# A change to a kernel

A Trainium2 kernel in Tile for eight cores. Each change is traced through the code before it is run; then its result is given, and at the end why.

## The inputs

From the reference program:

~~~python
D_MODEL = 1024
BATCH = 1
SEQ = 1024
DEPTH = 1
MIX_WIDTH = D_MODEL
POOL_WIDTH = MIX_WIDTH // 2
POOL_WINDOWS = (2, 4, 8, 16)
N_POOL_GROUPS = len(POOL_WINDOWS)
POOL_GROUP_DIM = POOL_WIDTH // N_POOL_GROUPS
ATTN_WIDTH = MIX_WIDTH - POOL_WIDTH
HEAD_DIM = 64
N_Q_HEADS = ATTN_WIDTH // HEAD_DIM
N_KV_HEADS = 2
GQA_GROUP = N_Q_HEADS // N_KV_HEADS
WINDOW = 128
BLOCK = 128
N_BUCKETS = 32
MAX_EXACT = N_BUCKETS // 2
MAX_DISTANCE = 128
IN_WIDTH = POOL_WIDTH + N_Q_HEADS * HEAD_DIM + 2 * N_KV_HEADS * HEAD_DIM
D_FF = -(-(8 * D_MODEL) // (3 * 256)) * 256
EPS = 1e-6
NEG_INF = -1e30
kernel_name = "hybrid_pool_swa_sink_t5bias_block"
_drawn_inputs = setup_float32
def setup_float32(seed: int = 0) -> dict:
    key = jax.random.key(0)
    ks = jax.random.split(key, 16)
    f32 = jnp.float32
    def w(k, shape, fan_in):
        return jax.random.normal(k, shape, f32) * (fan_in ** -0.5)
    def gain(k, shape):
        return 1.0 + 0.05 * jax.random.normal(k, shape, f32)
    return {
        "x": jax.random.normal(ks[0], (BATCH, SEQ, D_MODEL), f32),
        "g_pre_mix": gain(ks[1], (DEPTH, D_MODEL)),
        "w_in": w(ks[2], (DEPTH, D_MODEL, IN_WIDTH), D_MODEL),
        "w_pool": w(ks[3], (DEPTH, N_POOL_GROUPS, POOL_GROUP_DIM, POOL_GROUP_DIM), POOL_GROUP_DIM),
        "pool_scale": 1.0 + 0.1 * jax.random.normal(ks[4], (DEPTH, POOL_WIDTH), f32),
        "rel_bias": 0.5 * jax.random.normal(ks[5], (N_BUCKETS, N_Q_HEADS), f32),
        "sinks": 0.5 * jax.random.normal(ks[6], (DEPTH, N_Q_HEADS), f32),
        "w_out": w(ks[7], (DEPTH, MIX_WIDTH, D_MODEL), MIX_WIDTH),
        "g_post_mix": gain(ks[8], (DEPTH, D_MODEL)),
        "g_pre_ffn": gain(ks[9], (DEPTH, D_MODEL)),
        "w_gate": w(ks[10], (DEPTH, D_MODEL, D_FF), D_MODEL),
        "w_up": w(ks[11], (DEPTH, D_MODEL, D_FF), D_MODEL),
        "w_down": w(ks[12], (DEPTH, D_FF, D_MODEL), D_FF),
        "g_post_ffn": gain(ks[13], (DEPTH, D_MODEL)),
    }
def setup_float32(seed=0):
    import zlib
    import numpy as np
    out = dict(_drawn_inputs(seed))
    spreads = {}
    factors = {'sinks': 8.0}
    for name, (base, spread) in spreads.items():
        noise = np.random.default_rng([zlib.crc32(name.encode()), seed]).standard_normal(out[name].shape)
        drawn = base * np.exp(spread * noise) if base else spread * noise
        out[name] = __import__('jax').numpy.asarray(drawn.astype(out[name].dtype))
    for name, factor in factors.items():
        out[name] = (out[name] * factor).astype(out[name].dtype)
    return out
def setup_inputs():
    return {k: jnp.asarray(v).astype(jnp.bfloat16) for k, v in setup_float32(0).items()}
~~~

## The kernel

This version passes the check below.

~~~python
import math
import ml_dtypes
import numpy as np
import concourse.bass as bass
import concourse.tile as tile
from concourse import mybir
from concourse.libnrt import (
    PhysicalAddress,
    get_dma_mask_from_physical,
    logical_to_physical_core_id,
)
BF = mybir.dt.bfloat16
F32 = mybir.dt.float32
ALU = mybir.AluOpType
ACTF = mybir.ActivationFunctionType
ET = mybir.EngineType
NEG = -1e30
EPS = 1e-6
NF = 11
def input_shard_spec():
    return {
        "w_gate": (None, None, "hbm"),
        "w_up": (None, None, "hbm"),
        "w_down": (None, None, "hbm"),
    }
def _bucket_onehot():
    onehot = np.zeros((32, 128), np.float32)
    for n in range(128):
        if n < 16:
            b = n
        else:
            b = min(16 + int(math.log(n / 16.0) / math.log(8.0) * 16.0), 31)
        onehot[b, 127 - n] = 1.0
    return onehot.astype(ml_dtypes.bfloat16)
def _core_table():
    p = np.arange(128)[:, None]
    n = np.arange(128)[None, :]
    t = np.full((8, 128, 2, 128), 0.0, np.float32)
    t[:, :, 0, :] = np.where(n > 127 - p, 0.0, NEG)
    t[:, :, 1, :] = np.where(n <= 127 - p, 0.0, NEG)
    t[0, :, 0, :] = NEG
    return t.astype(ml_dtypes.bfloat16)
def _band_tables():
    cur = np.zeros((8, 128, 4, 128), np.float32)
    prev = np.zeros((8, 32, 4, 128), np.float32)
    n = np.arange(128)
    for r in range(8):
        for s in range(4):
            w = (2, 4, 8, 16)[s]
            cnt = np.minimum(n + 1, w) if r == 0 else np.full(128, w)
            lag = n[None, :] - n[:, None]
            cur[r, :, s, :] = ((lag >= 0) & (lag < w)) / cnt[None, :] - (lag == 0)
            if r:
                prev[r, :, s, :] = ((lag[96:] + 128) < w) / cnt[None, :]
    return cur.astype(ml_dtypes.bfloat16), prev.astype(ml_dtypes.bfloat16)
def kernel(tc, ins, outs):
    nc = tc.nc
    out = outs[0]
    c_onehot = nc.inline_tensor(_bucket_onehot(), name="c_onehot")
    c_core = nc.inline_tensor(_core_table(), name="c_core")
    cur, prev = _band_tables()
    c_band = nc.inline_tensor(cur, name="c_band")
    c_bandp = nc.inline_tensor(prev, name="c_bandp")
    c_id = nc.inline_tensor(
        np.stack([np.eye(128), np.eye(128)[::-1]], 1).astype(ml_dtypes.bfloat16),
        name="c_id",
    )
    d_rb = nc.dram_tensor("d_rb", [256, 8], BF)
    with (
        tc.sbuf_pool(name="sb", bufs=1) as sb,
        tc.sbuf_pool(name="wk", bufs=2) as wk,
        tc.psum_pool(name="pp", bufs=8) as pp,
        tc.manual_schedule(),
    ):
        _kernel(tc, nc, ins, out, sb, wk, pp, c_onehot, c_core, c_band, c_bandp, c_id, d_rb)
def _send(tc, cc, plan, sem, acquire=None, senders=lambda r: range(8) if r == 0 else ()):
    for arm in tc.SwitchCoreId([ET.Pool], n=512):
        rank = arm.logical % 8
        base = arm.logical - rank
        for tgt, o, i in plan(rank):
            phys = logical_to_physical_core_id(base + tgt, arm.node_id_4)
            pa = PhysicalAddress.from_phys(phys)
            mask = get_dma_mask_from_physical(arm.pa.phys, phys)
            cc.remote_dma(o, i, remote_sem=sem, pid=pa.pnc, routing_id=pa.rid,
                          dma_engine_mask=mask)
        if acquire is not None:
            total = 0
            for r in senders(rank):
                ps = logical_to_physical_core_id(base + r, arm.node_id_4)
                total += bin(get_dma_mask_from_physical(ps, arm.pa.phys)).count("1")
            if total:
                cc.wait_inc(sem, total, acquire=[acquire])
def _kernel(tc, nc, ins, out, sb, wk, pp, c_onehot, c_core, c_band, c_bandp, c_id, d_rb):
    x2d = ins["x"][0]
    win = ins["w_in"][0].rearrange("(c p) n -> p c n", p=128)
    def bank(nm):
        return pp.tile([128, 512], F32, name=nm, tag="ps")
    def after(ins_, on):
        tc.add_manual_dep(
            ins_.ins, on.ins.name,
            mybir.DependencyInfo(mybir.DependencyClass.Sync, mybir.DependencyReason.DATA),
            reason="paced load")
    h2T = sb.tile([128, 2, 8, 128], BF, name="h2T")
    x2o = sb.tile([128, 2, 512], BF, name="x2o")
    rxa = sb.tile([128, 2, NF, 128], BF, name="rxa")
    rxk = sb.tile([128, 3, 128], BF, name="rxk")
    rxu = sb.tile([128, 512], BF, name="rxu")
    rxs = sb.tile([128, 2, 1], F32, name="rxs")
    gat = sb.tile([128, 2, 4, 1024], BF, name="gat")
    ids = sb.tile([128, 2, 128], BF, name="ids")
    xt = sb.tile([128, 1024], BF, name="xt")
    wkv = sb.tile([128, 8, 256], BF, name="wkv")
    wq = sb.tile([128, 8, 512], BF, name="wq")
    wu = sb.tile([128, 8, 512], BF, name="wu")
    wout = sb.tile([128, 8, 1024], BF, name="wout")
    relb = sb.tile([32, 8], BF, name="relb")
    oneh = sb.tile([32, 128], BF, name="oneh")
    gr = sb.tile([8, 128], BF, name="gr")
    gr2 = sb.tile([12, 128], BF, name="gr2")
    snk = sb.tile([128, 8], BF, name="snk")
    cm = sb.tile([128, 2, 128], BF, name="cm")
    wpl = sb.tile([128, 4, 128], BF, name="wpl")
    gpm = sb.tile([128, 1024], BF, name="gpm")
    gpf = sb.tile([128, 512], BF, name="gpf")
    wg = sb.tile([128, 8, 1408], BF, name="wg")
    wup = sb.tile([128, 8, 1408], BF, name="wup")
    wdn = sb.tile([128, 2 * NF, 512], BF, name="wdn")
    wgv = ins["w_gate"][0].rearrange("(c p) n -> p c n", p=128)
    wuv = ins["w_up"][0].rearrange("(c p) n -> p c n", p=128)
    nc.scalar.dma_start(out=wpl[:], in_=ins["w_pool"][0].rearrange("g c d -> c g d"))
    nc.scalar.dma_start(out=relb[:], in_=ins["rel_bias"][:, :])
    nc.scalar.dma_start(out=oneh[:], in_=c_onehot[:])
    nc.scalar.dma_start(out=ids[:], in_=c_id[:])
    nc.scalar.dma_start(out=gr2[0:8, :], in_=ins["g_pre_ffn"][0].rearrange("(c p) -> c p", p=128))
    nc.scalar.dma_start(out=gr2[8:12, :], in_=ins["pool_scale"][0].rearrange("(c p) -> c p", p=128))
    s_pid = nc.sync.partition_id()
    s_tp = s_pid % 2
    row0 = nc.sync.snap(s_pid * 128)
    nc.sync.dma_start(out=xt[:], in_=x2d[bass.ds(row0, 128), :])
    nc.sync.dma_start(out=wkv[:], in_=win[:, :, 1024:1280])
    t_pid = nc.tensor.partition_id()
    t_tp = t_pid % 2
    aoff = [nc.tensor.snap(t_tp * (NF * 128)), nc.tensor.snap(t_tp * (-NF * 128) + NF * 128)]
    nc.gpsimd.dma_start(out=gr[:], in_=ins["g_pre_mix"][0].rearrange("(c p) -> c p", p=128))
    p_pid = nc.gpsimd.partition_id()
    nc.gpsimd.dma_start(out=snk[:], in_=ins["sinks"][:, :].to_broadcast([128, 8]))
    nc.gpsimd.dma_start(
        out=cm[:], in_=c_core[bass.ds(p_pid, 1)].rearrange("o p s n -> (o p) s n"))
    bandc = sb.tile([128, 4, 128], BF, name="bandc")
    bandp = sb.tile([128, 4, 128], BF, name="bandp")
    nc.gpsimd.dma_start(out=bandc[:], in_=c_band[bass.ds(p_pid, 1)].rearrange("o p s n -> (o p) s n"))
    nc.gpsimd.dma_start(
        out=bandp[96:128, :, :], in_=c_bandp[bass.ds(p_pid, 1)].rearrange("o p s n -> (o p) s n"))
    mhalf = sb.tile([128, 1], F32, name="mhalf")
    nc.vector.memset(mhalf[:], -0.5)
    ident, anti = ids[:, 0, :], ids[:, 1, :]
    warm = sb.tile([128, 1], F32, name="warm")
    nc.scalar.activation(warm[:], mhalf[:], ACTF.Exp)
    rps = bank("rps")
    wz = sb.tile([128, 512], BF, name="wz")
    nc.vector.memset(wz[:], 0.0)
    def warm_pe(n):
        wps = bank("wps")
        for _ in range(n):
            nc.tensor.matmul(wps[:], lhsT=wz[:, 0:128], rhs=wz[:], start=True, stop=True)
    warm_pe(3)
    nc.tensor.matmul(rps[:, 0:8], lhsT=oneh[:], rhs=relb[:], start=True, stop=True)
    rb = sb.tile([128, 8], BF, name="rb")
    nc.vector.tensor_copy(rb[:], rps[:, 0:8])
    last = []
    circ = sb.tile([128, 128, 8], BF, name="circ")
    bias1 = sb.tile([128, 8, 2, 128], BF, name="bias1")
    def load(o, i):
        d = nc.sync.dma_start(out=o, in_=i)
        if len(last) >= 3:
            after(d, last[-3])
        last.append(d)
        return d
    for j in range(2):
        nc.sync.dma_start(out=d_rb[128 * j:128 * j + 128, :], in_=rb[:])
    load(wq[:, :, 0:256], win[:, :, 512:768])
    nc.sync.dma_start(out=circ[:], in_=bass.AP(d_rb[:].tensor, 0, [[8, 128], [1, 1024]]))
    load(wu[:, 0:4, 0:256], win[:, 0:4, 0:256])
    wo = ins["w_out"][0]
    def loads1(dep):
        after(load(wu[:, 4:8, 0:256], win[:, 4:8, 0:256]), dep)
        load(wu[:, :, 256:512], win[:, :, 256:512])
        load(wq[:, :, 256:512], win[:, :, 768:1024])
        wo_load(2)
    def wo_load(j):
        return load(wout[:, 2 * j:2 * j + 2, :], wo[256 * j:256 * j + 256, :].rearrange("(c p) n -> p c n", p=128))
    def loads1b(dep):
        after(wo_load(0), dep)
        wo_load(1)
        wo_load(3)
        loads2()
    def loads2():
        load(gpm[:], ins["g_post_mix"][:, :].to_broadcast([128, 1024]))
        ffn_cols = [(a, a + 256 if a < 1280 else 1408) for a in range(0, 1408, 256)]
        ffn_pieces = []
        for a, b in ffn_cols:
            ffn_pieces += [(wg[:, :, a:b], wgv[:, :, a:b]), (wup[:, :, a:b], wuv[:, :, a:b])]
        for p in ffn_pieces:
            load(*p)
        for half in range(2):
            for a in range(0, NF, 4):
                b = min(a + 4, NF)
                r = (s_tp * 1408 if half == 0 else s_tp * -1408 + 1408) + a * 128
                load(wdn[:, half * NF + a:half * NF + b, :],
                     ins["w_down"][0][bass.ds(r, (b - a) * 128), :].rearrange("(c p) n -> p c n", p=128))
        load(gpf[:], ins["g_post_ffn"][:, bass.ds(s_tp * 512, 512)].to_broadcast([128, 512]))
    gkf = sb.tile([128, 20], F32, name="gkf")
    nsnk = sb.tile([128, 8], F32, name="nsnk")
    def rstd_of(early, late, nm):
        e = wk.tile([128, 1], F32, name=f"e_{nm}", tag="e_rstd", bufs=4)
        r = wk.tile([128, 1], F32, name=f"r_{nm}", tag="r_rstd", bufs=4)
        nc.gpsimd.tensor_scalar_add(e[:], early, EPS)
        nc.gpsimd.tensor_tensor(e[:], late, e[:], ALU.add)
        nc.gpsimd.tensor_tensor(r[:], e[:], mhalf[:], ALU.pow)
        return r
    def sumsq(ap, n, nm, eng="act"):
        junk = wk.tile([128, n], BF, name=f"j_{nm}", tag=f"junk_{eng}{n}")
        ms = wk.tile([128, 1], F32, name=f"ms_{nm}", tag="ms", bufs=8)
        if eng == "act":
            nc.scalar.activation(junk[:], ap, ACTF.Square, scale=1.0 / 32.0, accum_out=ms[:])
        else:
            nc.vector.scalar_tensor_tensor(junk[:], ap, 1.0 / 1024.0, ap, ALU.mult, ALU.mult,
                                           accum_out=ms[:])
        return ms
    def xsq():
        return [sumsq(xt[:, 0:512], 512, "xa"), sumsq(xt[:, 512:1024], 512, "xb", "dve")]
    def mkdiag(r, nm):
        diag = wk.tile([128, 128], BF, name=f"dg_{nm}", tag="diag")
        nc.vector.tensor_scalar_mul(diag[:], ident, r[:])
        return diag
    TPB = ((0, 1), (2, 3, 7), (4, 5, 6))
    def tp_pe(src, diag, nm):
        res = [bank(f"tp_{nm}{i}") for i in range(3)]
        for b, cs in enumerate(TPB):
            for j, c in enumerate(cs):
                nc.tensor.matmul(res[b][:, j * 128:(j + 1) * 128],
                                 lhsT=src[:, c * 128:(c + 1) * 128], rhs=diag[:],
                                 start=True, stop=True)
        return res
    def tp_ev(res, gsel, dst):
        for b in (0, 2):
            lo, n = TPB[b][0], len(TPB[b])
            nc.vector.tensor_tensor(
                dst[:, lo:lo + n, :], res[b][:, 0:n * 128].rearrange("p (c n) -> p c n", c=n),
                gkf[:, 8 * gsel + lo:8 * gsel + lo + n].unsqueeze(2).to_broadcast([128, n, 128]), ALU.mult)
        for j, c in enumerate(TPB[1]):
            nc.scalar.activation(dst[:, c, :], res[1][:, j * 128:(j + 1) * 128],
                                 ACTF.Copy, scale=gkf[:, 8 * gsel + c:8 * gsel + c + 1])
    hT = sb.tile([128, 8, 128], BF, name="hT")
    kvo = sb.tile([128, 3, 128], BF, name="kvo")
    qT = sb.tile([128, 4, 128], BF, name="qT")
    uN = sb.tile([128, 512], BF, name="uN")
    mixT = sb.tile([128, 8, 128], BF, name="mixT")
    def proj_q(v):
        qps = bank(f"qps{v}")
        for j in range(2):
            c = 2 * v + j
            for k in range(8):
                nc.tensor.matmul(qps[:, j * 128:(j + 1) * 128],
                                 lhsT=wq[:, k, c * 128:(c + 1) * 128],
                                 rhs=hT[:, k, :], start=(k == 0), stop=(k == 7))
        nc.scalar.activation(qT[:, 2 * v:2 * v + 2, :],
                             qps[:, 0:256].rearrange("p (a n) -> p a n", a=2), ACTF.Copy, scale=0.125)
    def proj_kv():
        kps, vps = bank("kps"), bank("vps")
        for k in range(8):
            nc.tensor.matmul(kps[:, 0:128], lhsT=wkv[:, k, 0:128], rhs=hT[:, k, :],
                             start=(k == 0), stop=(k == 7))
        for k in range(8):
            nc.tensor.matmul(vps[:, 0:128], lhsT=hT[:, k, :], rhs=wkv[:, k, 128:256],
                             start=(k == 0), stop=(k == 7))
        nc.scalar.copy(kvo[:, 0, :], kps[:, 0:128])
        nc.scalar.copy(kvo[64:128, 1, :], kps[0:64, 0:128])
        e = nc.scalar.copy(kvo[0:64, 1, :], kps[64:128, 0:128])
        nc.vector.tensor_copy(kvo[:, 2, :], vps[:, 0:128])
        _send(tc, cc, lambda r: [((r + 1) % 8, rxk[:], kvo[:])], cc.sems[8])
        return e
    def halo_wait(sem, dst):
        _send(tc, cc, lambda r: [], sem, acquire=dst, senders=lambda r: ((r - 1) % 8,))
    def proj_u(ups, j):
        for k in range(8):
            nc.tensor.matmul(ups[:, j * 256:(j + 1) * 256], lhsT=hT[:, k, :],
                             rhs=wu[:, k, j * 256:(j + 1) * 256], start=(k == 0), stop=(k == 7))
    def u_ev(ups, eng):
        e = eng(uN[:], ups[:])
        _send(tc, cc, lambda r: [((r + 1) % 8, rxu[96:128, :], uN[96:128, :])], cc.sems[12])
        return e
    def band_mm():
        bp = bank("bp")
        for s in range(4):
            nc.tensor.matmul(bp[:, s * 128:(s + 1) * 128], lhsT=rxu[96:128, s * 128:(s + 1) * 128],
                             rhs=bandp[96:128, s, :], start=True, stop=False)
            nc.tensor.matmul(bp[:, s * 128:(s + 1) * 128], lhsT=uN[:, s * 128:(s + 1) * 128],
                             rhs=bandc[:, s, :], start=False, stop=True)
        dT = wk.tile([128, 4, 128], BF, name="dT", tag="dT")
        nc.vector.tensor_copy(dT[:], bp[:].rearrange("p (s n) -> p s n", s=4))
        return dT
    def sc_args(i):
        kv, par = i // 2, i % 2
        return kv, par, slice(par * 64, (par + 1) * 64), kv ^ par
    def scores_own(i):
        kv, par, ps, ab = sc_args(i)
        res = bank(f"sps{i}")
        h0 = 4 * kv + par
        nc.tensor.matmul(res[:].rearrange("p (a n) -> p a n", a=2), lhsT=anti,
                         rhs=bias1[:, h0:h0 + 3:2, :, :].rearrange("p a k n -> p a (k n)"),
                         start=True, stop=False)
        for hp in range(2):
            nc.tensor.matmul(res[:, hp * 256 + 128:(hp + 1) * 256], lhsT=qT[ps, 2 * kv + hp, :],
                             rhs=kvo[ps, ab, :], start=False, stop=False)
        return res
    def scores_halo(i, res):
        kv, par, ps, ab = sc_args(i)
        for hp in range(2):
            nc.tensor.matmul(res[:, hp * 256:hp * 256 + 128], lhsT=qT[ps, 2 * kv + hp, :],
                             rhs=rxk[ps, ab, :], start=False, stop=(hp == 1))
    nsv = nsnk[:].rearrange("p (v h a) -> p v a h", h=2, a=2)
    class SM:
        pass
    def sm_new():
        o = SM()
        o.P = sb.tile([128, 8, 256], BF, name="P")
        o.m = sb.tile([128, 4, 2], F32, name="m")
        o.nm = sb.tile([128, 4, 2], F32, name="nm")
        o.es = sb.tile([128, 4, 2], F32, name="es")
        o.rs = sb.tile([128, 4, 2], F32, name="rs")
        o.PT = sb.tile([128, 4, 2, 2, 128], BF, name="PT")
        o.S = [None] * 4
        return o
    def sm_max(o, i):
        sl = o.S[i][:].rearrange("p (a n) -> p a n", a=2)
        sk = nsv[:, i // 2, i % 2, :]
        nc.vector.reduce_max(o.m[:, i, :], sl, axis=mybir.AxisListType.X)
        nc.vector.scalar_tensor_tensor(o.nm[:, i, :], o.m[:, i, :], -1.0, sk, ALU.mult, ALU.min)
        nc.gpsimd.tensor_sub(o.es[:, i, :], o.nm[:, i, :], sk)
    def sm_exp(o, i):
        for hp in range(2):
            nc.scalar.activation(o.P[:, 2 * i + hp, :], o.S[i][:, hp * 256:(hp + 1) * 256],
                                 ACTF.Exp, bias=o.nm[:, i, hp:hp + 1],
                                 accum_out=o.rs[:, i, hp:hp + 1])
        if i % 2:
            nc.scalar.activation(o.es[:, i - 1:i + 1, :], o.es[:, i - 1:i + 1, :], ACTF.Exp)
    def sm_fin(o, kv):
        rs = o.rs[:, 2 * kv:2 * kv + 2, :]
        nc.vector.tensor_add(rs, rs, o.es[:, 2 * kv:2 * kv + 2, :])
        nc.vector.reciprocal(rs, rs)
    def attn_pt(o, i, eng):
        pt = pp.tile([128, 2, 2, 128], BF, name=f"ptp{i}", tag="ps")
        for hp in range(2):
            for kb in range(2):
                nc.tensor.transpose(pt[:, kb, hp, :], o.P[:, 2 * i + hp, kb * 128:(kb + 1) * 128], ident)
        eng(o.PT[:, i], pt[:])
    mixN = sb.tile([128, 4, 2, 64], BF, name="mixN")
    def attn_pv(o, kv):
        po = pp.tile([128, 2, 2, 64], F32, name=f"po{kv}", tag="ps")
        for par in range(2):
            for hp in range(2):
                for kb in range(2):
                    nc.tensor.matmul(po[:, hp, par, :], lhsT=o.PT[:, 2 * kv + par, kb, hp, :],
                                     rhs=(rxk, kvo)[kb][:, 2, kv * 64:(kv + 1) * 64],
                                     start=(kb == 0), stop=(kb == 1))
        nc.vector.tensor_tensor(
            mixN[:, 2 * kv:2 * kv + 2, :, :], po[:],
            o.rs[:, 2 * kv:2 * kv + 2, :].rearrange("p a h -> p h a").unsqueeze(3).to_broadcast([128, 2, 2, 64]),
            ALU.mult)
    def mix_tp(kv, eng):
        tp = pp.tile([128, 2, 128], BF, name=f"mt{kv}", tag="ps")
        for c in range(2):
            nc.tensor.transpose(tp[:, c, :], mixN[:, 2 * kv + c, :, :].rearrange("p a n -> p (a n)"), ident)
        eng(mixT[:, 4 + 2 * kv:6 + 2 * kv, :], tp[:])
    def pool_mm(dT):
        mp = bank("mp")
        for s in range(4):
            nc.tensor.matmul(mp[:, s * 128:(s + 1) * 128], lhsT=wpl[:, s, :], rhs=dT[:, s, :],
                             start=True, stop=True)
        nc.vector.tensor_tensor(
            mixT[:, 0:4, :], mp[:].rearrange("p (s n) -> p s n", s=4),
            gkf[:, 16:20].unsqueeze(2).to_broadcast([128, 4, 128]), ALU.mult)
    mss = sb.tile([128, 2, 1], F32, name="mss")
    x2b = sb.tile([128, 1024], BF, name="x2b")
    aT = sb.tile([128, 2 * NF * 128], BF, name="aT")
    outb = sb.tile([128, 2, 512], BF, name="outb")
    def at_of(p):
        return aT[:, p * NF * 128:(p + 1) * NF * 128].rearrange("p (j n) -> p j n", n=128)
    def outproj(mx, ks):
        for hf in range(2):
            for k in ks:
                nc.tensor.matmul(mx[hf][:], lhsT=mixT[:, k, :], rhs=wout[:, k, hf * 512:(hf + 1) * 512],
                                 start=(k == 4), stop=(k == 7))
    def mid(mx):
        hs = [slice(0, 512), slice(512, 1024)]
        fg = sb.tile([128, 1024], F32, name="fg_m")
        ma = sumsq(mx[0][:], 512, "m0")
        mb = sumsq(mx[1][:], 512, "m1")
        nc.vector.tensor_tensor(fg[:, hs[0]], mx[0][:], gpm[:, hs[0]], ALU.mult)
        r = rstd_of(ma[:], mb[:], "m")
        nc.vector.tensor_tensor(fg[:, hs[1]], mx[1][:], gpm[:, hs[1]], ALU.mult)
        t = sb.tile([128, 512], BF, name="t_m")
        nc.scalar.activation(t[:], fg[:, hs[1]], ACTF.Copy, scale=r[:])
        nc.vector.scalar_tensor_tensor(x2b[:, hs[0]], fg[:, hs[0]], r[:], xt[:, hs[0]], ALU.mult, ALU.add)
        nc.vector.tensor_tensor(x2b[:, hs[1]], t[:], xt[:, hs[1]], ALU.add)
        ya = sumsq(x2b[:, hs[0]], 512, "y0")
        yb = sumsq(x2b[:, hs[1]], 512, "y1", "dve")
        return mkdiag(rstd_of(ya[:], yb[:], "y"), "y")
    def mid_tp(dg):
        tp_ev(tp_pe(x2b, dg, "y"), 1, h2T[:, 0, :, :])
        _send(tc, cc, lambda r: [(r ^ 1, h2T[:, 1, :, :], h2T[:, 0, :, :])], cc.sems[0])
        _send(tc, cc, lambda r: [(t, x2o[:, r % 2, :], x2b[:, (t % 2) * 512:(t % 2) * 512 + 512])
                                 for t in (r ^ 1, r)], cc.sems[1],
              acquire=x2o[:], senders=lambda r: (r, r ^ 1))
        cc.wait_inc(cc.sems[0], 16, acquire=[h2T[:, 1, :, :]])
    def ffn_up(b, lo, hi):
        for f0 in range(lo, hi, 2):
            nf = min(2, NF - f0)
            ps = pp.tile([128, 2, 2, 128], F32, name=f"gu{b}{f0}", tag="ps")
            for gu, w in ((0, wg), (1, wup)):
                for j in range(nf):
                    for k in range(8):
                        nc.tensor.matmul(ps[:, gu, j, :],
                                         lhsT=w[:, k, (f0 + j) * 128:(f0 + j + 1) * 128],
                                         rhs=h2T[:, b, k, :], start=(k == 0), stop=(k == 7))
            sg = wk.tile([128, 2, 128], F32, name=f"sg{b}{f0}", tag="sg", bufs=3)
            nc.scalar.activation(sg[:, 0:nf, :], ps[:, 0, 0:nf, :], ACTF.Silu)
            nc.vector.tensor_tensor(at_of(b)[:, f0:f0 + nf, :], sg[:, 0:nf, :], ps[:, 1, 0:nf, :], ALU.mult)
    def ffn_ship(p, lo, hi):
        sem = cc.sems[2 + 2 * p + (lo > 0)]
        _send(tc, cc, lambda r: [(r ^ 1, rxa[:, (r % 2) ^ p, lo:hi, :], at_of(p)[:, lo:hi, :])], sem)
        cc.wait_inc(sem, 16, acquire=[rxa[:, :, lo:hi, :]])
    def ffn_down(b, fp, lo, hi):
        own = aT[:, bass.ds(aoff[b], NF * 128)]
        for j in range(lo, hi):
            src = own[:, j * 128:(j + 1) * 128] if j < NF else rxa[:, b, j - NF, :]
            nc.tensor.matmul(fp[:], lhsT=src, rhs=wdn[:, j, :],
                             start=(j == 0), stop=(j == 2 * NF - 1))
    outv = out[0].rearrange("(s b p) d -> p b s d", b=2, p=128)
    def fin_a(b, fp):
        junk = wk.tile([128, 512], BF, name=f"j_o{b}", tag="junk_act512")
        nc.scalar.activation(junk[:], fp[:], ACTF.Square, scale=1.0 / 32.0, accum_out=mss[:, b, :])
        _send(tc, cc, lambda r: [(r ^ 1, rxs[:, b, :], mss[:, b, :])], cc.sems[6 + b])
        cc.wait_inc(cc.sems[6 + b], 16, acquire=[rxs[:, b, :]])
        fg = wk.tile([128, 512], F32, name=f"fg_o{b}", tag="fg_o")
        nc.vector.tensor_tensor(fg[:], fp[:], gpf[:], ALU.mult)
        return fg
    def fin_b(b, fg, pieces):
        r = rstd_of(mss[:, b, :], rxs[:, b, :], f"o{b}")
        n = 512 // pieces
        for i in range(pieces):
            s = slice(i * n, (i + 1) * n)
            nc.vector.scalar_tensor_tensor(outb[:, b, s], fg[:, s], r[:], x2o[:, b, s],
                                           ALU.mult, ALU.add)
            def plan(rk):
                sp, tp = rk // 2, rk % 2
                return [(0, gat[:, b, sp, tp * 512 + i * n:tp * 512 + (i + 1) * n], outb[:, b, s])]
            gv = gat[:, b, :, :].rearrange("p s (t i n) -> p s t i n", t=2, i=pieces)[:, :, :, i, :]
            ov = outv[:, b].rearrange("p s (t i n) -> p s t i n", t=2, i=pieces)[:, :, :, i, :]
            _send(tc, cc, plan, cc.sems[(9 if b == 0 else 10) + i], acquire=gv)
            with tc.If(s_pid == 0):
                if pieces == 1:
                    nc.sync.dma_start(out=outv[:, b], in_=gat[:, b, :, :])
                else:
                    for t in range(2):
                        nc.sync.dma_start(out=ov[:, :, t, :], in_=gv[:, :, t, :])
    V, A = nc.vector.tensor_copy, nc.scalar.copy
    q1 = xsq()
    r1 = rstd_of(q1[1][:], q1[0][:], "x1")
    with tc.collective(
        replica_groups=[list(range(8))],
        shared_outs=[rxk[:], rxu[96:128, :], h2T[:, 1, :, :], x2o[:], rxa[:], rxs[:], gat[:]],
        sems=13,
    ) as cc:
        warm_pe(6)
        gps = bank("gps")
        nc.tensor.matmul(gps[:, 0:8], lhsT=gr[:], rhs=ident[0:8, 0:8], start=True, stop=True)
        d1 = mkdiag(r1, "x1")
        nc.vector.tensor_copy(gkf[:, 0:8], gps[:, 0:8])
        t1 = tp_pe(xt, d1, "x1")
        tp_ev(t1, 0, hT)
        warm_pe(2)
        nc.vector.tensor_scalar_mul(nsnk[:], snk[:], -1.0)
        sm = sm_new()
        def bias_mask(v, kb, eng):
            eng.tensor_tensor(
                bias1[:, 4 * v:4 * v + 4, kb, :], circ[:, :, 4 * v:4 * v + 4].rearrange("p n h -> p h n"),
                cm[:, kb, :].unsqueeze(1).to_broadcast([128, 4, 128]), ALU.add)
        loads1(proj_kv())
        gps2 = bank("gps2")
        nc.tensor.matmul(gps2[:, 0:12], lhsT=gr2[:], rhs=ident[0:12, 0:12], start=True, stop=True)
        nc.vector.tensor_copy(gkf[:, 8:20], gps2[:, 0:12])
        proj_q(0)
        bias_mask(0, 0, nc.vector)
        bias_mask(0, 1, nc.vector)
        bias_mask(1, 1, nc.gpsimd)
        bias_mask(1, 0, nc.vector)
        halo_wait(cc.sems[8], rxk[:])
        ups = bank("ups")
        warm_pe(4)
        for i in range(2):
            sm.S[i] = scores_own(i)
            scores_halo(i, sm.S[i])
        for i in range(2):
            sm_max(sm, i)
            sm_exp(sm, i)
        proj_u(ups, 0)
        warm_pe(1)
        proj_u(ups, 1)
        e = u_ev(ups, V)
        loads1b(e)
        halo_wait(cc.sems[12], rxu[96:128, :])
        attn_pt(sm, 0, V)
        proj_q(1)
        attn_pt(sm, 1, V)
        for i in range(2, 4):
            sm.S[i] = scores_own(i)
            scores_halo(i, sm.S[i])
        sm_fin(sm, 0)
        for i in range(2, 4):
            sm_max(sm, i)
            sm_exp(sm, i)
        attn_pv(sm, 0)
        dT = band_mm()
        mix_tp(0, V)
        warm_pe(2)
        pool_mm(dT)
        mx = [bank(f"mx{i}") for i in range(2)]
        outproj(mx, (4, 5))
        attn_pt(sm, 2, A)
        attn_pt(sm, 3, V)
        nc.scalar.activation(warm[:], mhalf[:], ACTF.Silu)
        sm_fin(sm, 1)
        attn_pv(sm, 1)
        outproj(mx, (0, 1))
        mix_tp(1, V)
        outproj(mx, (2, 3))
        outproj(mx, (6, 7))
        warm_pe(20)
        dg = mid(mx)
        mid_tp(dg)
        ffn_up(0, 0, 6)
        ffn_ship(0, 0, 6)
        ffn_up(0, 6, NF)
        ffn_ship(0, 6, NF)
        ffn_up(1, 0, 6)
        ffn_ship(1, 0, 6)
        ffn_up(1, 6, NF)
        ffn_ship(1, 6, NF)
        fp0 = bank("fp0")
        ffn_down(0, fp0, 0, 22)
        fp1 = bank("fp1")
        ffn_down(1, fp1, 0, 3)
        fg0 = fin_a(0, fp0)
        fin_b(0, fg0, 1)
        ffn_down(1, fp1, 3, 22)
        fg1 = fin_a(1, fp1)
        fin_b(1, fg1, 2)
~~~

## The check

Each version is built for the chip and then run in the instruction-level simulator with its race detector on. The run must end, and the outputs must be finite and agree with the reference within bounds. A version can fail by a data race, a semaphore race, a deadlock, NaN or inf, wrong values, a read of memory that it has not written, or a refusal by the build. The simulator fills memory that was never written with NaN and refuses most reads of bytes that still belong to an earlier tile. Tile gives a tile its slot at its first write; tiles of one tag take their slots in the order in which the code first writes them, while other ready work may be reordered; a deadlock over slots is found when the kernel is built.

## Change 1, to the kernel above

~~~diff
--- before.py
+++ after.py
@@ -384,7 +384,6 @@
     mss = sb.tile([128, 2, 1], F32, name="mss")
     x2b = sb.tile([128, 1024], BF, name="x2b")
     aT = sb.tile([128, 2 * NF * 128], BF, name="aT")
-    outb = sb.tile([128, 2, 512], BF, name="outb")
     def at_of(p):
         return aT[:, p * NF * 128:(p + 1) * NF * 128].rearrange("p (j n) -> p j n", n=128)
     def outproj(mx, ks):
@@ -451,14 +450,15 @@
         n = 512 // pieces
         for i in range(pieces):
             s = slice(i * n, (i + 1) * n)
-            nc.vector.scalar_tensor_tensor(outb[:, b, s], fg[:, s], r[:], x2o[:, b, s],
+            nc.vector.scalar_tensor_tensor(gat[:, b, 0, s], fg[:, s], r[:], x2o[:, b, s],
                                            ALU.mult, ALU.add)
             def plan(rk):
                 sp, tp = rk // 2, rk % 2
-                return [(0, gat[:, b, sp, tp * 512 + i * n:tp * 512 + (i + 1) * n], outb[:, b, s])]
+                return [(0, gat[:, b, sp, tp * 512 + i * n:tp * 512 + (i + 1) * n], gat[:, b, 0, s])] if rk else []
             gv = gat[:, b, :, :].rearrange("p s (t i n) -> p s t i n", t=2, i=pieces)[:, :, :, i, :]
             ov = outv[:, b].rearrange("p s (t i n) -> p s t i n", t=2, i=pieces)[:, :, :, i, :]
-            _send(tc, cc, plan, cc.sems[(9 if b == 0 else 10) + i], acquire=gv)
+            _send(tc, cc, plan, cc.sems[(9 if b == 0 else 10) + i], acquire=gv,
+                  senders=lambda rk: range(1, 8) if rk == 0 else ())
             with tc.If(s_pid == 0):
                 if pieces == 1:
                     nc.sync.dma_start(out=outv[:, b], in_=gat[:, b, :, :])
@@ -537,7 +537,7 @@
         mix_tp(1, V)
         outproj(mx, (2, 3))
         outproj(mx, (6, 7))
-        warm_pe(20)
+        warm_pe(17)
         dg = mid(mx)
         mid_tp(dg)
         ffn_up(0, 0, 6)
~~~

### Trace

1. Hunks in diff order.
 - `outb` (SBUF, 128 x 2 x 512 BF, 2048 B per partition) goes away.
 - In `fin_b`, the vector result moves to `gat[:, b, 0, s]`.
 - `plan` takes `gat[:, b, 0, s]` as source and returns `[]` for rank 0.
 - The final `_send` gets `senders` = 1..7 on rank 0 and none elsewhere. Semaphores 9, 10 and 11 are concerned.
 - `warm_pe(20)` becomes `warm_pe(17)`, which uses a PSUM bank of tag `ps`.

2. Is `outb` used elsewhere? Its printed uses were the vector output and the send source, and both are replaced. SBUF use falls by 2 KiB, so space needs no sum.

3. Which bytes does each core write locally?
 - b=0 has pieces=1, n=512, s=0:512, giving `gat[:, 0, 0, 0:512]`.
 - b=1 has n=256. i=0 gives `gat[:, 1, 0, 0:256]` and i=1 gives `gat[:, 1, 0, 256:512]`.
 - The output is bf16 in SBUF and `x2o[:, b, s]` has the same shape [128, n]. `fg` and `x2o` both start at partition 0, so the Vector quadrant hazard is absent. The operands are legal.

4. Does a remote write land on core 0's local bytes? The destination is `gat[:, b, sp, tp*512 + i*n : ...]`.
 - Rank 1: sp=0, tp=1, columns 512 and up of slot 0.
 - Rank 2: sp=1, columns 0 and up.
 - Rank 7: sp=3, tp=1.
 - Only rank 0 would name slot 0, columns 0:512, and its plan is now empty. The seven remote ranges and the local one are disjoint.

5. Is core 0's local result in the right place? Rank 0 formerly sent to sp=0, tp=0, which is `gat[:, b, 0, i*n:(i+1)*n]`, exactly `gat[:, b, 0, s]`. The seven arrivals plus the local write cover all 4 x 1024 columns of each b. No column read by the output DMA stays unwritten.

6. On ranks 1..7, can anyone overwrite the source while a send reads it? Every plan targets core 0 only, so no remote write reaches `gat` on those cores. The next local write covers another b or another piece: 0:256 against 256:512. The source bytes are written once. The `If(s_pid == 0)` reads do not run there.

7. Do the counts match? On rank 0 `_send` sums mask bits for r=1..7, and the increments come from those seven `remote_dma` calls with the matching mask. The self-send's increments and its term in the sum vanish together. Leaving either one would have hung or let the wait pass early; neither is left. Ranks 1..7 get an empty tuple, total 0 and no wait, as under the default. Each of 9, 10 and 11 has one wait per run.

8. Is core 0's output DMA ordered after its own vector write? The self-send used to give that order through the semaphore. The seven remote arrivals do not imply it, since core 0 may be the slowest. What remains is tracked access:
 - `scalar_tensor_tensor(gat[:, b, 0, s], ...)` writes bytes that `nc.sync.dma_start(out=outv[:, b], in_=gat[:, b, :, :])` reads, on the same core and in the same tile.
 - For b=1 the read is `gv[:, :, t, :]`. With t=0 and i=0 it contains slot 0, columns 0:256, again the written bytes.
 - `acquire=gv` sits between them and names the same bytes, and the switch traced before the read also reads `gat[:, b, 0, s]` in the other arms. An acquire treated as a write follows the vector write; otherwise the direct read-after-write edge stays. Either way the DMA waits. The body of `wait_inc` is not printed.

9. Does a local write to a tile in `shared_outs` meet an earlier hazard? `gat` is in no access before `fin_b` other than its declaration in the collective, and the local write is traced after entry. Peers write only their own disjoint pieces of core 0. The Trainium skill does not say anything against a local write there.

10. Could the Pool queue deadlock? Core 0 waits in `fin_b(0)` for seven sends. Each needs only that core's `fin_a(0)` exchange on `cc.sems[6]`, and core 0 issues its own part of that before its wait. For b=1, `fin_a(1)` comes before the waits on 10 and 11. There is no cycle.

11. Do the lambdas bind properly? `plan` and `senders` are called inside `_send` in the same trip, so i and n are current. `if rk else []` applies to the whole list, and an empty plan loops zero times, as `halo_wait` does.

12. `warm_pe(17)` drops three matmuls into an unread bank, each with `start=True`. One tile of tag `ps` is still first written at that place, so slot order stays. The clock page of the Trainium skill (TensorE: Matmul & The Clock Gate) ties such filler to speed, not values.

13. No fault is found. The riskiest access is core 0's direct write into `gat` without a self-send. It is closed by the tracked overlap with `in_=gat[:, b, :, :]`, and the matching counts by `range(1, 8)` beside the empty rank-0 plan. A pass is expected, with leftover risk in how the collective treats local writes to shared outputs.

Verdict before the run: it passes the check (chance of passing: 83 in 100).

### Result

The version passed the check.

## Why change 1 passed

A near version deadlocked:

~~~text
concourse.bass_interp.DeadlockException: Deadlock detected!
 Core 0 deadlocked waiting for Sem110 (collective_9_88), sem=80 is_ge 96 in instruction I-32463
 Core 0 deadlocked waiting for Sem97 (barrier_Pool_Activation_PE_DVE_SP_release), sem=0 is_ge 1 in instruction I-21267
~~~

From that version to this one:

~~~diff
--- before.py
+++ after.py
@@ -458,5 +458,6 @@
             gv = gat[:, b, :, :].rearrange("p s (t i n) -> p s t i n", t=2, i=pieces)[:, :, :, i, :]
             ov = outv[:, b].rearrange("p s (t i n) -> p s t i n", t=2, i=pieces)[:, :, :, i, :]
-            _send(tc, cc, plan, cc.sems[(9 if b == 0 else 10) + i], acquire=gv)
+            _send(tc, cc, plan, cc.sems[(9 if b == 0 else 10) + i], acquire=gv,
+                  senders=lambda rk: range(1, 8) if rk == 0 else ())
             with tc.If(s_pid == 0):
                 if pieces == 1:
~~~

The change could most easily have broken at the count on core 0. `plan` ends in `if rk else []`, so rank 0 no longer sends to itself. `_send` still totals mask bits over `senders(rank)` and announces the total with `cc.wait_inc(sem, total, acquire=[acquire])`. The line that keeps it right is `senders=lambda rk: range(1, 8) if rk == 0 else ()`, which counts only ranks that do send.

The near version lacks this argument, so the default `range(8) if r == 0` applied. Its message says "sem=80 is_ge 96" on `collective_9_88` of core 0. The missing 16 is the absent self-send's share, and the seven senders give 80. That the semaphore belongs to one of the `fin_b` slots is likely, since the message does not name the line. The second wait, on the barrier release, is likely a consequence.

The rule is that an announced total must equal the increments really sent. It comes from the code and the message.

Data order holds too. The seven remote ranges miss `gat[:, b, 0, s]` on core 0, and the output DMA reads the locally written bytes, so tracking orders it after the vector write. `wait_inc` holds accesses to `gv` that come later, not earlier ones. The local write of piece i=1 touches columns 256:512, outside the piece i=0 `gv` columns 0:256 and 512:768.

The trace in hindsight. Step 7 decided it: the self-send's increments and its term in the sum "vanish together". The near run confirms the pairing, 96 against 80. Step 10 is false in "Each needs only that core's `fin_a(0)` exchange": the sent bytes also depend on `x2o` (`cc.sems[1]`) and, through `ffn_down`, on `rxa` (`cc.sems[2]` to `cc.sems[5]` already for b=0, since every `ffn_ship` acquires both halves of `rxa` and all four are traced before `ffn_down(0, ...)`). Its "Core 0 waits in `fin_b(0)`" is also off, since `wait_inc` executes nothing on Pool by default and it is later accesses to `gv` that wait. The absence of a cycle still stands. Step 8 left the body of `wait_inc` open and step 9 rested on the skill's silence about local writes to shared outputs. The pass shows that neither the order of the output DMA nor the local write is a fault in the simulator; it does not show the body of `wait_inc`, and the chip was not run.

To carry over. When one rank's send is dropped from a collective exchange, recount the announced total on the receiver over exactly the ranks whose plan still sends to that receiver, and check that the local write replacing it lies outside every remote range and is tracked into the later read.
